# A change to a kernel

A Trainium2 kernel in raw Bass. Each change is traced through the code before it is run; then its result is given, and at the end why.

## The inputs

From the reference program:

~~~python
D_MODEL = 1024
BATCH = 1
SEQ = 256
DEPTH = 1
PLE_DIM = 256
D_POOL = 512
POOL_WINDOWS = (2, 4, 8, 16)
N_POOL_GROUPS = len(POOL_WINDOWS)
POOL_GROUP = D_POOL // N_POOL_GROUPS
D_ATTN = D_MODEL - D_POOL
N_HEADS = 8
HEAD_DIM = D_ATTN // N_HEADS
MOBA_BLOCK = 256
MOBA_TOPK = 3
Q_CHUNK = 32
NUM_BUCKETS = 32
MAX_DISTANCE = 128
D_FF = 2816
CONV_WIDTH = 3
EPS = 1e-6
D_IN = D_POOL + 3 * D_ATTN
DEPTH_2 = 2
N_MEM = 256
N_MIXERS = 3
HEAD_DIM_2 = 64
MIX_HEADS = 12
MIX_WIDTH = MIX_HEADS * HEAD_DIM_2
XA_HEADS = 4
XA_WIDTH = XA_HEADS * HEAD_DIM_2
OUT_IN = MIX_WIDTH + XA_WIDTH
ROPE_THETA = 500000.0
ROT_DIM = HEAD_DIM_2 // 4
LN_EPS = 1e-5
RMS_EPS = 1e-6
DEEPNORM_ALPHA = (2.0 * DEPTH_2) ** 0.25
DEEPNORM_BETA = (8.0 * DEPTH_2) ** -0.25
NSA_KV_HEADS = 4
NSA_GROUP = MIX_HEADS // NSA_KV_HEADS
NSA_KV_WIDTH = NSA_KV_HEADS * HEAD_DIM_2
CMP_LEN = 32
CMP_STRIDE = 16
CMP_HIDDEN = 128
SEL_BLOCK = 64
SEL_TOPK = 16
WINDOW = 512
NSA_QBLOCK = 32
MLA_Q_RANK = 256
def setup_inputs(seed=0):
    out = dict(first_inputs(seed))
    for name, value in second_inputs(seed + 1).items():
        if name != "x":
            out[name + "_2"] = value
    return out
def setup_inputs(seed=0):
    import zlib
    import numpy as np
    out = dict(_drawn_inputs(seed))
    spreads = {}
    factors = {'conv_b': 3.584,
     'nsa_cmp_pe_2': 6.227,
     'mla_q_norm_2': 8.0,
     'mla_kv_norm_2': 8.0,
     'moe_b_grp_2': 6.314,
     'moe_b_exp_2': 8.0}
    for name, (base, spread) in spreads.items():
        noise = np.random.default_rng([zlib.crc32(name.encode()), seed]).standard_normal(out[name].shape)
        drawn = base * np.exp(spread * noise) if base else spread * noise
        out[name] = __import__('jax').numpy.asarray(drawn.astype(out[name].dtype))
    for name, factor in factors.items():
        out[name] = (out[name] * factor).astype(out[name].dtype)
    return out
~~~

## The kernel

This version passes the check below. Parts that the changes do not touch are left out, as marked.

~~~python
from contextlib import ExitStack
import numpy as np
import concourse.bass as bass
from concourse import mybir
F32 = mybir.dt.float32
I32 = mybir.dt.int32
ALU = mybir.AluOpType
ACT = mybir.ActivationFunctionType
AX = mybir.AxisListType
T, D = 256, 1024
KC = 8
BIG = 1.0e30
DFF = 2816
NJ = DFF // 128
ALPHA = 4.0 ** 0.25
CAP = 64
NCMP = 15
TWO_PI_INV = float(np.float32(1.0 / (2.0 * np.pi)))
MAGIC = float(1.5 * 2.0 ** 23)
def two_pi_parts():
    parts, rest = [], 2.0 * np.pi
    for _ in range(4):
        m, e = np.frexp(rest)
        p = np.ldexp(np.floor(m * 512.0) / 512.0, e)
        parts.append(float(p))
        rest -= p
    return parts
def constants():
    ident = np.eye(128, dtype=np.float32)
    p = np.arange(128)[:, None]
    s = np.arange(256)[None, :]
    causal = np.where(s - 128 <= p, 0.0, BIG).astype(np.float32)
    j = np.arange(384)
    dist = 255 - j
    n = np.maximum(dist, 0)
    nf = np.maximum(n, 1).astype(np.float32)
    large = 16 + (np.log(nf / np.float32(16)) / np.float32(np.log(8.0)) * np.float32(16)).astype(np.int32)
    bucket = np.where(n < 16, n, np.minimum(large, 31))
    onehot = np.zeros((33, 384), np.float32)
    ok = dist >= 0
    onehot[bucket[ok], j[ok]] = -1.0
    onehot[32, ~ok] = BIG
    cnt = np.zeros((4, 16), np.float32)
    for g, w in enumerate((2, 4, 8, 16)):
        cnt[g] = np.float32(1.0) / np.minimum(np.arange(16) + 1, w).astype(np.float32)
    inv = np.concatenate([
        np.float32(500000.0) ** (-np.arange(0, 16, 2, dtype=np.float32) / np.float32(16)),
        np.float32(10000.0) ** (-np.arange(0, 32, 2, dtype=np.float32) / np.float32(32)),
    ]).astype(np.float32)
    end = np.arange(NCMP) * 16 + 31
    t = np.arange(256)
    cok = (end[None, :] <= t[:, None]).astype(np.float32).reshape(2, 128, NCMP).transpose(1, 0, 2)
    rank = np.array([4.0, 3.0, 2.0, 1.0], np.float32)
    row = np.concatenate([inv, cnt.reshape(-1), rank])
    row = np.broadcast_to(row, (128, row.size))
    return np.ascontiguousarray(np.concatenate(
        [ident, causal, np.ascontiguousarray(cok).reshape(128, 30), row, ident[::-1],
         (p < np.arange(128)[None, :]).astype(np.float32), np.ones((128, 128), np.float32),
         np.broadcast_to(np.arange(CAP, dtype=np.float32) - 1000.0, (128, CAP))], axis=1), np.float32), onehot
C_ID, C_MASK, C_COK, C_INV, C_CNT, C_RANK, C_FLIP, C_UP, C_ONE, C_IOTA = 0, 128, 384, 414, 438, 502, 506, 634, 762, 890
C_ALL = C_IOTA + CAP
class Queue:
    def __init__(self, sem, serial=False):
        self.sem, self.count, self.ops, self.seen = sem, 0, [], {}
        self.serial = serial
    def wait(self, *toks):
        for tok in toks:
            if tok is None:
                continue
            if isinstance(tok, list):
                self.wait(*tok)
                continue
            sem, n = tok
            if self.seen.get(sem.name, 0) < n:
                self.seen[sem.name] = n
                self.ops.append(("wait", sem, n))
    def do(self, fn, *toks, inc=True):
        self.wait(*toks)
        if self.serial and self.count:
            self.wait((self.sem, self.count))
        if not inc:
            self.ops.append(("op", fn, None, 0))
            return None
        self.count += 1
        self.ops.append(("op", fn, self.sem, 1))
        return (self.sem, self.count)
    def dma(self, fn, sem, *toks):
        self.wait(*toks)
        self.ops.append(("op", fn, sem, 16))
    def emit(self, eng, ops=None):
        for op in self.ops if ops is None else ops:
            if op[0] == "wait":
                eng.wait_ge(op[1], op[2])
            elif op[0] == "branch":
                n = eng.value_load(op[1], min_val=0, max_val=T)
                with eng.If(n <= CAP):
                    self.emit(eng, op[2])
                with eng.Else():
                    self.emit(eng, op[3])
            elif op[0] == "level":
# ... lines 101 to 108 left out
    def __init__(self, ap):
        self.ap, self.free = ap, []
        Place.made.append(self)
class Ring:
    def __init__(self, places):
        self.places, self.at = places, 0
    def take(self):
        p = self.places[self.at % len(self.places)]
        self.at += 1
        return p
def build(nc, ins, out, const, onehot, scratch):
    ctx = ExitStack()
    Place.made.clear()
    with ctx:
        def sb(name, shape, dt=F32):
            return ctx.enter_context(nc.sbuf_tensor(name, shape, dt))
        def sem(name):
            return ctx.enter_context(nc.semaphore(name))
        PE, V, S, G, SP = (Queue(sem(n)) for n in ("s_pe", "s_dve", "s_act", "s_pool", "s_sp"))
        G.serial = V.serial = S.serial = True
        banks = [Place(ctx.enter_context(nc.psum_tensor(f"ps{i}", [128, 512], F32))) for i in range(8)]
        work = Ring(banks[0:4])
        acc = banks[4:8]
        NSLOT = 5
# ... lines 133 to 139 left out
        def fetch(units):
            got = [stream(*u) for u in units]
            ahead.extend(got)
        def fork(count, tok, short, long):
# ... lines 144 to 165 left out
            join = []
            for k, q in enumerate(queues):
                two = [e[0][k] for e in ends]
                q.count = max(c for c, _, _ in two) + 1
                if q is SP:
                    q.count -= 1
                else:
                    for c, _, ops in two:
                        ops.append(("level", q.count - c))
                    join.append((q.sem, q.count))
                q.seen = {n: min(two[0][1][n], two[1][1][n]) for n in two[0][1] if n in two[1][1]}
                q.ops = start[k][2] + [("branch", count, two[0][2], two[1][2])]
            for p in Place.made:
                p.free = list(join)
            return join
        def stream(*parts):
            if ahead:
                return ahead.pop(0)
            sl = wring.take()
            for dst, src in parts:
                SP.dma(lambda e, d=dst(sl.ap), s=src: e.dma_start(d, s), sl.sem, sl.free)
                sl.n += 16
            sl.free = []
            return sl, (sl.sem, sl.n)
        def cols(w, kc, n0, n):
            return (lambda a: a[:, 0:kc * n].rearrange("p (c n) -> p c n", c=kc),
                    w[:, n0:n0 + n].rearrange("(c p) n -> p c n", p=128))
        def wview(sl, kc, n):
            return sl.ap[:, 0:kc * n].rearrange("p (c n) -> p c n", c=kc)
        x = sb("x", [128, 2, D])
        hT = sb("hT", [128, KC, T])
        yT = sb("yT", [128, KC, T])
        z = sb("z", [128, 2, D])
        cst = sb("cst", [128, C_ALL])
        colv = sb("colv", [128, 112])
        gains = [Place(sb(f"gain{i}", [128, D])) for i in range(2)]
        for i, g in enumerate(gains):
            g.sem, g.n = sem(f"s_g{i}"), 0
        arena = sb("arena", [128, 12360])
        Lb = Ring([Place(sb(f"L{i}", [128, 512])) for i in range(2)])
        Pb = Ring([Place(sb(f"P{i}", [128, 512])) for i in range(3)])
        Tb = Ring([Place(sb(f"PT{i}", [128, 512])) for i in range(3)])
        small = sb("small", [128, 1600])
        mkT = sb("mkT", [128, 2, 2, T])
        mv = sb("mv", [128, 2, 2, T])
        wge = sb("wge", [128, 2, KC, 20])
        bge = sb("bge", [128, 2, 20])
        w2c = sb("w2c", [128, 2, 64])
        ident = cst[:, C_ID:C_ID + 128]
        mask = cst[:, C_MASK:C_MASK + 256]
        cok = cst[:, C_COK:C_COK + 30].rearrange("p (t n) -> p t n", t=2)
        sm_at = [0]
        def sm(n):
            a = small[:, sm_at[0]:sm_at[0] + n]
            sm_at[0] += n
            return a
        ar_at = [0]
        def ar(n):
            a = arena[:, ar_at[0]:ar_at[0] + n]
            ar_at[0] += n
            assert ar_at[0] <= 12360
            return a
        G_MIX, G_FFN, PSC, QN, KN, CW, CB = 0, 8, 16, 20, 22, 23, 89
        s_x, s_cst, s_mem, s_small = sem("s_x"), sem("s_cst"), sem("s_mem"), sem("s_small")
        s_early, s_bias, s_out = sem("s_early"), sem("s_bias"), sem("s_out")
        ar_at[0] = 0
        mem = ar(2 * D).rearrange("p (t d) -> p t d", t=2)
        memT = ar(KC * T).rearrange("p (c t) -> p c t", c=KC)
        rows = ar(128)
        relx = ar(8)
# ... lines 236 to 255 left out
        NROWS = at
# ... lines 257 to 284 left out
        def gain(i, row):
            g = gains[i]
            SP.dma(lambda e, a=g.ap, r=row: e.dma_start(a[:, :], r.partition_broadcast(128)), g.sem, g.free)
            g.n += 16
            g.free = []
            return g, (g.sem, g.n)
        half_pow = sm(8)
        k_pow = G.do(lambda e: e.memset(half_pow, -0.5))
        def rsqrt(dst, src, eps, scale, tok):
            a = V.do(lambda e: e.tensor_scalar(dst, src, scale, eps, ALU.mult, ALU.add), tok)
            n = src.shape[-1]
            return G.do(lambda e: e.tensor_tensor(dst, dst, half_pow[:, 0:n], ALU.pow), a, k_pow)
# ... lines 297 to 299 left out
        flip = [0]
        def evac(dst, src, tok, scale=None, eng=None):
            if eng is None:
                flip[0] ^= 1
                eng = "S" if flip[0] else "V"
            if eng == "S":
                if scale is None:
                    return S.do(lambda e: e.copy(dst, src), tok)
                return S.do(lambda e: e.mul(dst, src, scale), tok)
            if scale is None:
                return V.do(lambda e: e.tensor_copy(dst, src), tok)
            return V.do(lambda e: e.tensor_scalar(dst, src, scale, None, ALU.mult), tok)
        def turn(src, dst, tok, gcol=None, dfree=()):
# ... lines 313 to 331 left out
        def rms_turn(src, tok, gcol, dst, dfree=()):
            for t in range(2):
                a = S.do(lambda e, t=t: e.activation(z[:, t, :], src[:, t, :], ACT.Square,
                                                     accum_out=sq[:, t:t + 1]), tok)
            r = rsqrt(rstd[:, 0:2], sq[:, 0:2], 1e-6, 1.0 / D, a)
            for t in range(2):
                k = V.do(lambda e, t=t: e.tensor_scalar(z[:, t, :], src[:, t, :], rstd[:, t:t + 1], None, ALU.mult), r)
            return turn(z, dst, k, gcol, dfree)
        def lin_tok(lT, ltok, kcs, w, n0, n, use):
            sl, wt = stream(cols(w, kcs, n0, n))
            wv = wview(sl, kcs, n)
            for t in range(2):
                bk = work.take()
                PE.wait(ltok, bk.free, wt)
                for k in range(kcs):
                    d = PE.do(lambda e, b=bk.ap, k=k, t=t: e.matmul(
# ... lines 348 to 352 left out
        def lin_feat(lT, ltok, kcs, w, n0, n, use):
            sl, wt = stream(cols(w, kcs, n0, n))
            wv = wview(sl, kcs, n)
            for c in range(n // 256):
                bk = work.take()
                PE.wait(ltok, bk.free, wt)
                for q in range(2):
                    for k in range(kcs):
# ... lines 361 to 366 left out
        def out_proj(lT, ltok, w, use):
            for hf in range(2):
                d = lin_tok(lT, ltok, KC, w, hf * 512, 512, lambda t, b, tok, hf=hf: use(t, hf, b, tok))
            return d
        def rms_add(g, gtok, ytoks, ss):
            a = V.do(lambda e: e.tensor_reduce(sq[:, 4:6], ss, AX.X, ALU.add), ytoks)
            r = rsqrt(rstd[:, 2:4], sq[:, 4:6], 1e-6, 1.0 / D, a)
            res = []
            for t in range(2):
                k = V.do(lambda e, t=t: e.scalar_tensor_tensor(
                    z[:, t, :], z[:, t, :], rstd[:, 2 + t:3 + t], g.ap[:, :], ALU.mult, ALU.mult), r, gtok)
                k2 = G.do(lambda e, t=t: e.tensor_tensor(x[:, t, :], x[:, t, :], z[:, t, :], ALU.add), k)
                res.append(k2)
            g.free = [k]
            return res
        ss4 = sm(4).rearrange("p (t h) -> p t h", t=2)
        def keep_sq(t, hf, b, tok):
            a = V.do(lambda e: e.tensor_copy(z[:, t, hf * 512:hf * 512 + 512], b[:, :]), tok)
            jk = Lb.take()
            k = S.do(lambda e: e.activation(jk.ap[:, :], z[:, t, hf * 512:hf * 512 + 512], ACT.Square,
                                            accum_out=ss4[:, t, hf:hf + 1]), a, jk.free)
            jk.free = [k]
            return k
        st = sm(24).rearrange("p (t h s) -> p t h s", t=2, h=2)
        mvv = sm(4).rearrange("p (t s) -> p t s", t=2)
        def add_stats(t, hf, b, tok):
            a = V.do(lambda e: e.scalar_tensor_tensor(
                z[:, t, hf * 512:hf * 512 + 512], x[:, t, hf * 512:hf * 512 + 512], ALPHA, b[:, :],
                ALU.mult, ALU.add), tok)
            V.do(lambda e: e.bn_stats(st[:, t, hf, :], z[:, t, hf * 512:hf * 512 + 512]), a)
            return a
# ... lines 398 to 490 left out
        def pair_jobs(heads, make):
            jobs = []
            for h in range(heads):
                for t in range(2):
                    j = make(h, t)
                    j.update(t=t, half=h % 2, pair=h // 2, first=(h % 2 == 0 and t == 0), last=(h % 2 == 1 and t == 1))
                    jobs.append(j)
            return jobs
        def msk(t):
            return (mask[:, 128:256], 128) if t == 0 else (mask[:, 0:256], 256)
        bk = work.take()
# ... lines 502 to 504 left out
        bk.free = [T_col]
# ... lines 506 to 529 left out
        T_trig = S.do(lambda e: e.activation(trig, trig, ACT.Sin), b1)
        def rope(x1, x2, k, lo, hi, heads, tmp, tok, p=128):
            n = hi - lo
            c, s = trig[0:p, 0, k, lo:hi], trig[0:p, 1, k, lo:hi]
# ... lines 534 to 544 left out
        bk = work.take()
# ... lines 546 to 548 left out
        bk.free = [k]
# ... lines 550 to 564 left out
        bk = work.take()
        d = PE.do(lambda e, b=bk.ap: e.transpose(b[:, 0:64], pes[0:64, :], ident[0:64, 0:64]), bk.free)
        T_peT = V.do(lambda e, b=bk.ap: e.tensor_copy(peT, b[:, 0:64]), d)
        bk.free = [T_peT]
# ... lines 569 to 575 left out
            def keep_k(c, b, tok, i=i):
                k = evac(mkT[:, i, :, :], b[:, :].rearrange("p (c t) -> p c t", c=2), tok)
                T_mk.append(k)
                return k
            def keep_v(t, b, tok, i=i):
                k = evac(mv[:, i, t, :], b[:, 0:256], tok)
                T_mk.append(k)
                return k
# ... lines 584 to 593 left out
        def keep(dst, key, scale=None):
            def use(c, b, tok):
                k = evac(dst[:, 2 * c:2 * c + 2, :], b[:, :].rearrange("p (c t) -> p c t", c=2), tok, scale)
                toks[key].append(k)
                return k
            return use
        lin_feat(hT, T_hT, KC, w_in, 512, 512, keep(qT, "q", -0.125))
        lin_feat(hT, T_hT, KC, w_in, 1024, 512, keep(kT, "k"))
        def keep_vt(t, b, tok):
            k = evac(vt[:, t, :], b[:, :], tok)
            toks["v"].append(k)
            return k
# ... lines 606 to 608 left out
        def moba(h, t):
            w = 128 * (t + 1)
            r, c = 64 * (h % 2), h // 2
            bt = btab[:, h, 128:256] if t == 0 else btab[:, h, :]
            return dict(S=[(qT[r:r + 64, c, t * 128:t * 128 + 128], kT[r:r + 64, c, 0:w], w, bt, None)],
                        v=[[vt[:, s, h * 64:h * 64 + 64] for s in range(2)]])
        def moba_out(p, b, tok):
            k = evac(yT[:, 4 + p, :], b[:, 0:256], tok)
            T_y.append(k)
            return k
# ... lines 619 to 641 left out
        def keep_y(t, hf, b, tok):
            k = keep_sq(t, hf, b, tok)
            yk.append(k)
            return k
# ... lines 646 to 648 left out
        ar_at[0] = 0
# ... lines 650 to 659 left out
        for u in range(NJ // 2):
# ... lines 661 to 666 left out
            for q in range(2):
                j = 2 * u + q
                bk = work.take()
                PE.wait(bk.free, wt, T_h2)
                for gv in range(2):
                    for k in range(KC):
# ... lines 673 to 690 left out
        bk = work.take()
# ... lines 692 to 696 left out
        bk.free = [T_pT]
        w_down = ins["w_down"][0]
        for u in range(6):
# ... lines 700 to 703 left out
            for c in range(n):
                j = 4 * u + c
                PE.wait(wt, T_f[j])
                if j == 0:
                    PE.wait(*[b.free for b in acc])
# ... lines 709 to 722 left out
        def keep_sg(t, hf, b, tok):
            k = S.do(lambda e: e.activation(sgm[:, t, hf * 512:hf * 512 + 512], b[:, :], ACT.Sigmoid), tok)
            return k
# ... lines 726 to 728 left out
        sl, wt = stream((lambda a: a[:, 0:2048].rearrange("p (c n) -> p c n", c=2),
                         ins["w_ple"][0].rearrange("(c p) n -> p c n", p=128)))
        wv = wview(sl, 2, 1024)
        for o in range(4):
            t, hf = o // 2, o % 2
            bk = work.take()
            PE.wait(bk.free, wt, T_pT)
            for k in range(2):
                d = PE.do(lambda e, b=bk.ap, k=k, t=t, hf=hf, wv=wv: e.matmul(
# ... lines 738 to 745 left out
        sl.free = [d]
        def cross(i, xqT, tok):
            def make(h, t):
                r, c = 64 * (h % 2), h // 2
                return dict(S=[(xqT[r:r + 64, c, t * 128:t * 128 + 128], mkT[r:r + 64, i, c, :], 256, None, None)],
                            v=[[mv[:, i, s, h * 64:h * 64 + 64] for s in range(2)]])
            def fin(p, b, tok2):
                k = evac(yT[:, 6 + p, :], b[:, 0:256], tok2)
                T_y.append(k)
                return k
            attention(pair_jobs(4, make), [*tok, *T_mk], fin)
        def turn_cols(src, c0, chunks, dst, tok, scale=None, step=128):
            res = []
            for c in range(0, chunks, 2):
# ... lines 760 to 784 left out
        def bc(a, n=4):
            return a.unsqueeze(2).broadcast_to([128, 2, n])
        def first_max(dst, src, mx, tok):
            a = V.do(lambda e: e.tensor_reduce(mx, src, AX.X, ALU.max), tok)
            a = V.do(lambda e: e.tensor_tensor(c4, src, bc(mx), ALU.is_equal), a)
            a = V.do(lambda e: e.tensor_tensor(c4, c4, rank, ALU.mult), a)
            a = V.do(lambda e: e.tensor_reduce(r2[4], c4, AX.X, ALU.max), a)
            return V.do(lambda e: e.tensor_tensor(dst, c4, bc(r2[4]), ALU.is_equal), a)
# ... lines 793 to 795 left out
        def moe(i, tok, after):
# ... lines 797 to 837 left out
            for col, rows_, l, t, first, last in ((0, 128, up, 0, True, True), (16, 128, one, 0, True, False),
                                                  (16, 128, up, 1, False, True), (32, 1, one[:, 0:1], 0, True, False),
                                                  (32, 1, one[:, 0:1], 1, False, True)):
                d = PE.do(lambda e, b=bk.ap, c=col, r=rows_, l=l, t=t, f=first, z_=last: e.matmul(
                    b[0:r, c:c + 16], l, pick[:, t, :, :].rearrange("p g j -> p (g j)"), start=f, stop=z_), inc=last)
            a = V.do(lambda e, b=bk.ap: e.tensor_reduce(most, b[0:1, 32:48], AX.X, ALU.max), d)
            T_most = V.do(lambda e: e.tensor_copy(most_i, most), a)
# ... lines 845 to 850 left out
            order.append(("d", 15))
            def unit(kind, ex):
                if kind == "d":
                    return [(lambda a: a[:, 0:4096].rearrange("p (c n) -> p c n", c=4),
                             ins["moe_w_down_2"][i, ex].rearrange("(c p) n -> p c n", p=128))]
                return [cols(ins["moe_w_gate_2" if kind == "g" else "moe_w_up_2"][i, ex], KC, 0, 512)]
            fetch([unit(*u) for u in order[:NSLOT]])
            todo = list(order)
            def weights(kind, ex):
                assert todo.pop(0) == (kind, ex)
                sl, wt = stream(*unit(kind, ex))
                return sl, wt, wview(sl, 4, 1024) if kind == "d" else wview(sl, KC, 512)
            def short():
                todo[:] = order
                ur, yb = Ring(banks[0:2]), banks[2:4]
                P4 = hT[:, :, :].rearrange("p c t -> p (c t)").rearrange("p (t e s) -> p t e s", t=2, e=16)
                Pg4 = z[:, :, :].rearrange("p t (e s) -> p t e s", e=16)
                kP = []
                for t in range(2):
                    io = cst[:, C_IOTA:C_IOTA + CAP].unsqueeze(1).broadcast_to([128, 16, CAP])
                    pt = pos[:, t * 16:t * 16 + 16].unsqueeze(2).broadcast_to([128, 16, CAP])
                    k = V.do(lambda e, t=t, io=io, pt=pt: e.tensor_tensor(P4[:, t], io, pt, ALU.is_equal), T_pos)
                    kP.append(k)
                for t in range(2):
                    gt = gate[:, t, :].unsqueeze(2).broadcast_to([128, 16, CAP])
                    kG = G.do(lambda e, t=t, gt=gt: e.tensor_tensor(Pg4[:, t], P4[:, t], gt, ALU.mult), kP)
                def gather(p):
                    xg = xgs.take()
                    ks = []
                    for hf in range(2):
                        bk = ur.take()
                        PE.wait(bk.free, kP)
                        for c in range(4):
                            for t in range(2):
                                d = PE.do(lambda e, b=bk.ap, c=c, t=t, kc=4 * hf + c: e.matmul(
                                    b[:, c * 128:c * 128 + 128], x[:, t, kc * 128:kc * 128 + 128],
                                    P4[:, t, 2 * p:2 * p + 2, :].rearrange("p e s -> p (e s)"),
                                    start=(t == 0), stop=(t == 1)), inc=(c == 3 and t == 1))
                        k = evac(xg.ap[:, hf * 512:hf * 512 + 512], bk.ap[:, :], [d, *xg.free])
                        bk.free = [k]
                        ks.append(k)
                    bk, bt = ur.take(), bts.take()
                    PE.wait(bk.free, kG)
                    for t in range(2):
                        d = PE.do(lambda e, b=bk.ap, t=t: e.transpose(
                            b[:, t * 128:t * 128 + 128], Pg4[:, t, 2 * p:2 * p + 2, :].rearrange("p e s -> p (e s)"),
                            ident), inc=(t == 1))
                    kb = evac(bt.ap, bk.ap[:, 0:256], [d, *bt.free])
                    bk.free = [kb]
                    return xg, ks, bt, kb
                def down(ex, hd, kh):
                    sl, wt, wv = weights("d", ex)
                    r = 64 * (ex % 2)
                    PE.wait(wt, kh)
                    if ex % 2 == 0:
                        PE.wait(yb[0].free, yb[1].free)
                    for hf in range(2):
                        for f in range(4):
                            d = PE.do(lambda e, hf=hf, f=f, r=r, wv=wv, hd=hd: e.matmul(
                                yb[hf].ap[r:r + 64, :], hd.ap[:, f * CAP:f * CAP + CAP], wv[:, f, hf * 512:hf * 512 + 512],
                                start=(f == 0), stop=(f == 3)), inc=(hf == 1 and f == 3))
                    sl.free, hd.free = [d], [d]
                    if ex % 2 == 0:
                        return None
                    ye = yes.take()
                    ks = []
                    for hf in range(2):
                        k = evac(ye.ap[:, hf * 512:hf * 512 + 512], yb[hf].ap[:, :], [d, *ye.free])
                        yb[hf].free = [k]
                        ks.append(k)
                    return ye, ks
                def scatter(p, ye, ky, bt, kb):
                    PE.wait(ky, kb)
                    if p == 0:
                        PE.wait(*[b.free for b in acc])
                    for o in range(4):
                        t, hf = o // 2, o % 2
                        d = PE.do(lambda e, o=o, t=t, hf=hf: e.matmul(
                            acc[o].ap[:, :], bt.ap[:, t * 128:t * 128 + 128], ye.ap[:, hf * 512:hf * 512 + 512],
                            start=(p == 0), stop=(p == 7)), inc=(o == 3))
                    ye.free, bt.free = [d], [d]
                got = {0: gather(0)}
                prev, back = None, None
                for ex in range(16):
                    p = ex // 2
                    xg, kx, bt, kb = got[p]
                    sg, gt_, wg = weights("g", ex)
                    su, ut_, wu = weights("u", ex)
                    bk, hd, tm = ur.take(), hds1.take(), tms1.take()
                    PE.wait(bk.free, kx)
                    for gv, wv, wt in ((0, wg, gt_), (1, wu, ut_)):
                        PE.wait(wt)
                        for f in range(4):
                            for k in range(KC):
                                c0 = k * 128 + (ex % 2) * CAP
                                d = PE.do(lambda e, b=bk.ap, gv=gv, f=f, k=k, wv=wv, c0=c0, xg=xg: e.matmul(
                                    b[:, (gv * 4 + f) * CAP:(gv * 4 + f) * CAP + CAP], wv[:, k, f * 128:f * 128 + 128],
                                    xg.ap[:, c0:c0 + CAP], start=(k == 0), stop=(k == KC - 1)),
                                    inc=(f == 3 and k == KC - 1))
                        (sg if gv == 0 else su).free = [d]
                    if ex % 2:
                        xg.free = [d]
                    a = S.do(lambda e, b=bk.ap, t=tm.ap: e.activation(t, b[:, 0:4 * CAP], ACT.Silu), d, tm.free)
                    a = V.do(lambda e, b=bk.ap, t=tm.ap, h=hd.ap: e.tensor_tensor(
                        h, t, b[:, 4 * CAP:8 * CAP], ALU.mult), a, hd.free)
                    tm.free, bk.free = [a], [a]
                    if ex % 2 and p + 1 < 8:
                        got[p + 1] = gather(p + 1)
                    if prev is not None:
                        y = down(*prev)
                        if back is not None:
                            scatter(*back)
                            back = None
                        if y is not None:
                            pp = prev[0] // 2
                            back = (pp, *y, *got[pp][2:4])
                    prev = (ex, hd, a)
                y = down(*prev)
                if back is not None:
                    scatter(*back)
                scatter(7, *y, *got[7][2:4])
                fetch(after)
            def long():
                todo[:] = order
                bk = work.take()
                PE.wait(bk.free)
                for t in range(2):
                    d = PE.do(lambda e, b=bk.ap, t=t: e.transpose(
                        b[0:16, t * 128:t * 128 + 128], gate[:, t, :], ident), inc=(t == 1))
                T_gT = V.do(lambda e, b=bk.ap: e.tensor_copy(gT[0:16, :], b[0:16, 0:256]), d)
                bk.free = [T_gT]
                def down(ex, hd, toks_h):
                    sl, wt, wv = weights("d", ex)
                    PE.wait(wt, *toks_h)
                    if ex == 0:
                        PE.wait(*[b.free for b in acc])
                    for f in range(4):
                        for o in range(4):
                            t, hf = o // 2, o % 2
                            d = PE.do(lambda e, o=o, t=t, hf=hf, f=f, wv=wv, hd=hd.ap: e.matmul(
                                acc[o].ap[:, :], hd[:, f * 256 + t * 128:f * 256 + t * 128 + 128],
                                wv[:, f, hf * 512:hf * 512 + 512], start=(ex == 0 and f == 0),
                                stop=(ex == 15 and f == 3)), inc=(f == 3 and o == 3))
                    sl.free = [d]
                    hd.free = [d]
                prev = None
                for ex in range(16):
                    hd = hds.take()
                    sg, gt_, wg = weights("g", ex)
                    su, ut_, wu = weights("u", ex)
                    bk = work.take()
                    d = PE.do(lambda e, b=bk.ap, ex=ex: e.matmul(
                        b[:, 0:256], ident[0:16, ex:ex + 1].broadcast_to([16, 128]), gT[0:16, :],
                        start=True, stop=True), bk.free, T_gT)
                    gbc = gbcs.take()
                    kb = S.do(lambda e, b=bk.ap, g=gbc.ap: e.copy(g, b[:, 0:256]), d, gbc.free)
                    bk.free = [kb]
                    toks_h = []
                    for f in range(4):
                        bk = work.take()
                        PE.wait(bk.free, gt_, ut_)
                        for gv, wv in ((0, wg), (1, wu)):
                            for k in range(KC):
                                d = PE.do(lambda e, b=bk.ap, gv=gv, wv=wv, k=k, f=f: e.matmul(
                                    b[:, gv * 256:gv * 256 + 256], wv[:, k, f * 128:f * 128 + 128], hT[:, k, :],
                                    start=(k == 0), stop=(k == KC - 1)), inc=(gv == 1 and k == KC - 1))
                        tm = tms.take()
                        a = S.do(lambda e, b=bk.ap, t=tm.ap: e.activation(t, b[:, 0:256], ACT.Silu), d, tm.free)
                        a = V.do(lambda e, b=bk.ap, t=tm.ap: e.tensor_tensor(t, t, b[:, 256:512], ALU.mult), a)
                        bk.free = [a]
                        k = G.do(lambda e, t=tm.ap, g=gbc.ap, h=hd.ap, f=f: e.tensor_tensor(
                            h[:, f * 256:f * 256 + 256], t, g, ALU.mult), a, kb, hd.free)
                        tm.free = [k]
                        toks_h.append(k)
                    gbc.free = [k]
                    sg.free = su.free = [d]
                    if prev is not None:
                        down(*prev)
                    prev = (ex, hd, toks_h)
                down(*prev)
                fetch(after)
# ... lines 1032 to 1041 left out
        ar_at[0] = 0
        NP = 2600
# ... lines 1044 to 1058 left out
            def keep_pj(t, b, tok, c=c, n=n):
                k = evac(pj[:, t, c * 512:c * 512 + n], b[:, 0:n], [tok, *T_ar])
                pv.append(k)
                return k
# ... lines 1063 to 1087 left out
        for kv in range(2):
# ... lines 1089 to 1092 left out
            b2 = [work.take(), work.take()]
            PE.wait(wt, T_kc, b2[0].free, b2[1].free)
            for l in range(32):
                for hf in range(2):
# ... lines 1097 to 1119 left out
        bk = work.take()
# ... lines 1121 to 1125 left out
        bk.free = [T_kcT]
        pc = [ar(180).rearrange("p (h n) -> p h n", h=12) for _ in range(2)]
# ... lines 1128 to 1160 left out
        for c in range(6):
            bk = work.take()
            PE.wait(bk.free, T_pc)
            for q in range(4):
                h, t = 2 * c + q // 2, q % 2
                d = PE.do(lambda e, b=bk.ap, q=q, h=h, t=t: e.transpose(
                    b[0:NCMP, q * 128:q * 128 + 128], pc[t][:, h, :], ident), inc=(q == 3))
            T_PcT = evac(PcT2[c][0:NCMP, :, :],
                         bk.ap[0:NCMP, :].rearrange("p (h t) -> p h t", h=2), d)
            bk.free = [T_PcT]
            pv.append(T_PcT)
        def nsa(h, t):
            mk, w = msk(t)
            r, c, kv = 64 * (h % 2), h // 2, h // 3
            q = qT2[r:r + 64, c, t * 128:t * 128 + 128]
            return dict(
                S=[(q, ksT[r:r + 64, kv + 1 - h % 2, 0:w], w, mk, sgt[:, t, 3 * h + 1:3 * h + 2]),
                   (q, kwT[r:r + 64, kv + 1 - h % 2, 0:w], w, mk, sgt[:, t, 3 * h + 2:3 * h + 3])],
                v=[[pj[:, s, 1536 + kv * 64:1536 + kv * 64 + 64] for s in range(2)],
                   [pj[:, s, 2048 + kv * 64:2048 + kv * 64 + 64] for s in range(2)]],
                extra=[(kcm[1][0:NCMP, kv, :], PcT[h][0:NCMP, t * 128:t * 128 + 128])])
        def mix_out(p, b, tok):
            k = evac(yT[:, p, :], b[:, 0:256], tok)
            T_y.append(k)
            return k
        V.wait(T_gate)
        attention(pair_jobs(12, nsa), [*T_q, *T_ks, *T_kw, *pv, *T_cm, *T_kc], mix_out)
        cross(0, xqT, T_xq)
        def join(i):
            def use(t, hf, b, tok):
                return add_stats(t, hf, b, tok)
            out_proj(yT, list(T_y), ins["w_out_2"][i], use)
            return layer_norm(i, 0)
        T_xa = join(0)
        T_mixed = list(T_xa)
        ar_at[0] = 0
        hds = Ring([Place(ar(1024)) for _ in range(2)])
        gbcs = Ring([Place(ar(256)) for _ in range(2)])
        tms = Ring([Place(ar(256)) for _ in range(3)])
        gT = ar(256)
        ar_at[0] = 0
        xgs = Ring([Place(ar(1024)) for _ in range(2)])
        bts = Ring([Place(ar(256)) for _ in range(3)])
        yes = Ring([Place(ar(1024)) for _ in range(2)])
        hds1 = Ring([Place(ar(256)) for _ in range(2)])
        tms1 = Ring([Place(ar(256)) for _ in range(2)])
        w_m = ins["mla_w_in_2"][0]
        u_uq = (lambda a: a[:, 0:2304].rearrange("p (c n) -> p c n", c=2),
                ins["mla_w_uq_2"][0].rearrange("(c p) n -> p c n", p=128))
        u_ukv = (lambda a: a[:, 0:1536], ins["mla_w_ukv_2"][0])
        T_xb = moe(0, T_xa, [[cols(w_m, KC, 0, 512)], [cols(w_m, KC, 512, 160)], [u_uq], [u_ukv],
                             [cols(ins["w_out_2"][1], KC, 0, 512)]])
        T_y.clear()
        T_xT = turn(x, hT, T_xb)
        ar_at[0] = 0
        pm = ar(2 * 672).rearrange("p (t n) -> p t n", t=2)
        cqT = ar(2 * T).rearrange("p (c t) -> p c t", c=2)
        ckT = ar(T).rearrange("p (c t) -> p c t", c=1)
        xqT2 = ar(2 * T).rearrange("p (c t) -> p c t", c=2)
        qks = [Place(ar(768).rearrange("p (t h d) -> p t h d", t=2, h=4)) for _ in range(2)]
        trq = [ar(64).rearrange("p (h d) -> p h d", h=4) for _ in range(4)]
        vm = ar(2 * 768).rearrange("p (t h d) -> p t h d", t=2, h=12)
        qT3 = ar(12 * T).rearrange("p (h t) -> p h t", h=12)
        kT3 = ar(12 * T).rearrange("p (h t) -> p h t", h=12)
        assert ar_at[0] <= 12360
        pv2 = []
        for n0, n in ((0, 512), (512, 160)):
            def keep_pm(t, b, tok, n0=n0, n=n):
                k = evac(pm[:, t, n0:n0 + n], b[:, 0:n], [tok, *T_xb])
                pv2.append(k)
                return k
            lin_tok(hT, T_xT, KC, w_m, n0, n, keep_pm)
        sqm = sm(4).rearrange("p (n t) -> p n t", n=2)
        rsm = sm(4).rearrange("p (n t) -> p n t", n=2)
        jk = Lb.take()
        S.wait(jk.free)
        for t in range(2):
            for n, (c0, w) in enumerate(((0, 256), (256, 128))):
                a = S.do(lambda e, t=t, n=n, c0=c0, w=w: e.activation(
                    jk.ap[:, 0:w], pm[:, t, c0:c0 + w], ACT.Square, accum_out=sqm[:, n, t:t + 1]), pv2)
        jk.free = [a]
        r0 = rsqrt(rsm[:, 0, :], sqm[:, 0, :], 1e-6, 1.0 / 256, a)
# ... lines 1243 to 1252 left out
        bk = work.take()
# ... lines 1254 to 1260 left out
        bk.free = [k]
        T_cq.append(k)
        bk = work.take()
# ... lines 1264 to 1269 left out
        bk.free = [k]
# ... lines 1271 to 1321 left out
        def mla(h, t):
            mk, w = msk(t)
            return dict(S=[(qT3[0:96, h, t * 128:t * 128 + 128], kT3[0:96, h, 0:w], w, mk, None)],
                        v=[[vm[:, s, h, :] for s in range(2)]])
# ... lines 1326 to 1334 left out
        def _(e):
            SP.emit(e)
        @block.tensor
        def _(e):
            PE.emit(e)
        @block.vector
        def _(e):
            V.emit(e)
        @block.scalar
        def _(e):
            S.emit(e)
        @block.gpsimd
        def _(e):
            G.emit(e)
_INS = ["x", "p", "rel_bias", "g_mix_pre", "g_mix_post", "g_ffn_pre", "g_ffn_post", "w_in", "w_pool", "pool_scale",
# ... lines 1350 to 1353 left out
def kernel(**inputs):
# ... lines 1355 to 1360 left out
    def give(name, a):
        arrays[name] = a
        return nc.dram_tensor(name, a.shape, _mybir.dt.from_np(a.dtype), kind="ExternalInput").ap()
    for name in _INS:
        args[name] = give(f"in_{name}", _np.ascontiguousarray(inputs[name]))
    cst, onehot = constants()
    cst_d, oh_d = give("const_rows", cst), give("const_onehot", onehot)
    scratch = nc.dram_tensor("bias_rows", (8, 384), F32, kind="Internal").ap()
    out = nc.dram_tensor("out", (1, T, D), F32, kind="ExternalOutput").ap()
# ... lines 1370 to 1373 left out
~~~

## The check

Each version is built for the chip and then run in the instruction-level simulator with its race detector on. The run must end, and the outputs must be finite and agree with the reference within bounds. A version can fail by a data race, a semaphore race, a deadlock, NaN or inf, wrong values, a read of memory that it has not written, or a refusal by the build. The simulator fills memory that was never written with NaN and refuses most reads of bytes that still belong to an earlier tile.

## Change 1, to the kernel above

~~~diff
--- before.py
+++ after.py
@@ -3,6 +3,7 @@
 import concourse.bass as bass
 from concourse import mybir
 F32 = mybir.dt.float32
+F32R = mybir.dt.float32r
 I32 = mybir.dt.int32
 ALU = mybir.AluOpType
 ACT = mybir.ActivationFunctionType
@@ -56,9 +57,11 @@
     return np.ascontiguousarray(np.concatenate(
         [ident, causal, np.ascontiguousarray(cok).reshape(128, 30), row, ident[::-1],
          (p < np.arange(128)[None, :]).astype(np.float32), np.ones((128, 128), np.float32),
-         np.broadcast_to(np.arange(CAP, dtype=np.float32) - 1000.0, (128, CAP))], axis=1), np.float32), onehot
+         np.broadcast_to(np.arange(CAP, dtype=np.float32) - 1000.0, (128, CAP)),
+         np.concatenate([np.eye(CAP)] * 2)], axis=1), np.float32), onehot
 C_ID, C_MASK, C_COK, C_INV, C_CNT, C_RANK, C_FLIP, C_UP, C_ONE, C_IOTA = 0, 128, 384, 414, 438, 502, 506, 634, 762, 890
-C_ALL = C_IOTA + CAP
+C_TWO = C_IOTA + CAP
+C_ALL = C_TWO + CAP
 class Queue:
     def __init__(self, sem, serial=False):
         self.sem, self.count, self.ops, self.seen = sem, 0, [], {}
@@ -201,6 +204,10 @@
         gains = [Place(sb(f"gain{i}", [128, D])) for i in range(2)]
         for i, g in enumerate(gains):
             g.sem, g.n = sem(f"s_g{i}"), 0
+        with ExitStack() as same:
+            xgr = [same.enter_context(nc.sbuf_tensor(f"xgr{i}", [128, 2048], F32R)) for i in range(2)]
+            whr = [same.enter_context(nc.sbuf_tensor(f"whr{i}", [128, 2, 512], F32R)) for i in range(3)]
+            wlr = [same.enter_context(nc.sbuf_tensor(f"wlr{i}", [128, 2, 512], F32R)) for i in range(3)]
         arena = sb("arena", [128, 12360])
         Lb = Ring([Place(sb(f"L{i}", [128, 512])) for i in range(2)])
         Pb = Ring([Place(sb(f"P{i}", [128, 512])) for i in range(3)])
@@ -876,6 +883,7 @@
                     kG = G.do(lambda e, t=t, gt=gt: e.tensor_tensor(Pg4[:, t], P4[:, t], gt, ALU.mult), kP)
                 def gather(p):
                     xg = xgs.take()
+                    v = xg.ap.rearrange("p (e k h s) -> p h k e s", e=2, k=KC, h=2)
                     ks = []
                     for hf in range(2):
                         bk = ur.take()
@@ -886,7 +894,14 @@
                                     b[:, c * 128:c * 128 + 128], x[:, t, kc * 128:kc * 128 + 128],
                                     P4[:, t, 2 * p:2 * p + 2, :].rearrange("p e s -> p (e s)"),
                                     start=(t == 0), stop=(t == 1)), inc=(c == 3 and t == 1))
-                        k = evac(xg.ap[:, hf * 512:hf * 512 + 512], bk.ap[:, :], [d, *xg.free])
+                        b4 = bk.ap[:, :].rearrange("p (c e s) -> p c e s", c=4, e=2)
+                        part = [[v[:, h, 4 * hf:4 * hf + 4, ee, :] for h in range(2)] for ee in range(2)]
+                        for ee, (hi, lo) in enumerate(part):
+                            k = S.do(lambda e, hi=hi, b4=b4, ee=ee: e.copy(hi, b4[:, :, ee, :]), d, xg.free)
+                        V.wait(k)
+                        for ee, (hi, lo) in enumerate(part):
+                            k = V.do(lambda e, hi=hi, lo=lo, b4=b4, ee=ee: e.tensor_tensor(
+                                lo, b4[:, :, ee, :], hi.bitcast(F32), ALU.subtract))
                         bk.free = [k]
                         ks.append(k)
                     bk, bt = ur.take(), bts.take()
@@ -898,8 +913,29 @@
                     kb = evac(bt.ap, bk.ap[:, 0:256], [d, *bt.free])
                     bk.free = [kb]
                     return xg, ks, bt, kb
+                parts, dn, cut = [], {}, [0]
+                def split():
+                    ex, r = divmod(cut[0], 8)
+                    if ex == 16:
+                        return
+                    kind, j = "gu"[r // 4], r % 4
+                    cut[0] += 1
+                    if r == 0 and ex >= 2:
+                        dn[ex - 2] = weights("d", ex - 2)
+                    if j == 0:
+                        now[:] = weights(kind, ex)
+                    sl, wt, wv = now
+                    pc = pieces.take()
+                    hi, lo = pc.ap
+                    src = wv[:, 2 * j:2 * j + 2, :]
+                    a = S.do(lambda e: e.copy(hi[:, :, :], src), wt, pc.free)
+                    k = V.do(lambda e: e.tensor_tensor(lo[:, :, :], src, hi[:, :, :].bitcast(F32), ALU.subtract), a, wt)
+                    if j == 3:
+                        sl.free = [k]
+                    parts.append((pc, k))
+                now = []
                 def down(ex, hd, kh):
-                    sl, wt, wv = weights("d", ex)
+                    sl, wt, wv = dn.pop(ex) if ex in dn else weights("d", ex)
                     r = 64 * (ex % 2)
                     PE.wait(wt, kh)
                     if ex % 2 == 0:
@@ -929,45 +965,58 @@
                             acc[o].ap[:, :], bt.ap[:, t * 128:t * 128 + 128], ye.ap[:, hf * 512:hf * 512 + 512],
                             start=(p == 0), stop=(p == 7)), inc=(o == 3))
                     ye.free, bt.free = [d], [d]
+                prev = None
+                for _ in range(3):
+                    split()
                 got = {0: gather(0)}
-                prev, back = None, None
                 for ex in range(16):
                     p = ex // 2
                     xg, kx, bt, kb = got[p]
-                    sg, gt_, wg = weights("g", ex)
-                    su, ut_, wu = weights("u", ex)
-                    bk, hd, tm = ur.take(), hds1.take(), tms1.take()
-                    PE.wait(bk.free, kx)
-                    for gv, wv, wt in ((0, wg, gt_), (1, wu, ut_)):
-                        PE.wait(wt)
-                        for f in range(4):
-                            for k in range(KC):
-                                c0 = k * 128 + (ex % 2) * CAP
-                                d = PE.do(lambda e, b=bk.ap, gv=gv, f=f, k=k, wv=wv, c0=c0, xg=xg: e.matmul(
-                                    b[:, (gv * 4 + f) * CAP:(gv * 4 + f) * CAP + CAP], wv[:, k, f * 128:f * 128 + 128],
-                                    xg.ap[:, c0:c0 + CAP], start=(k == 0), stop=(k == KC - 1)),
-                                    inc=(f == 3 and k == KC - 1))
-                        (sg if gv == 0 else su).free = [d]
+                    raw = []
+                    for gv in range(2):
+                        bk = ur.take()
+                        PE.wait(bk.free, kx)
+                        for j in range(4):
+                            pc, kp = parts.pop(0)
+                            PE.wait(kp)
+                            for q in range(2):
+                                c0 = (ex % 2) * 1024 + (2 * j + q) * 128
+                                for w in pc.ap:
+                                    d = PE.do(lambda e, b=bk.ap, xg=xg.ap, c0=c0, w=w, q=q, f=(j == 0 and q == 0
+                                              and w is pc.ap[0]), z_=(j == 3 and q == 1 and w is pc.ap[1]): e.matmul(
+                                        b[:, :], xg[:, c0:c0 + 128], w[:, q, :], start=f, stop=z_),
+                                        inc=(q == 1 and w is pc.ap[1]))
+                            pc.free = [d]
+                            if gv == 0 or j == 0:
+                                split()
+                        r = (Lb, Pb)[gv].take()
+                        k = evac(r.ap[:, :], bk.ap[:, :], [d, *r.free], eng="SV"[gv])
+                        bk.free = [k]
+                        raw.append((r, k))
                     if ex % 2:
                         xg.free = [d]
+                    for _ in range(3):
+                        split()
+                    y = down(*prev) if prev is not None else None
+                    bk, hd, tm = ur.take(), hds1.take(), tms1.take()
+                    PE.wait(bk.free)
+                    for gv, (r, k) in enumerate(raw):
+                        PE.wait(k)
+                        for f in range(4):
+                            d = PE.do(lambda e, b=bk.ap, o=(gv * 4 + f) * CAP, r=r.ap, f=f: e.matmul(
+                                b[:, o:o + CAP], r[:, f * 128:f * 128 + 128], cst[:, C_TWO:C_TWO + CAP],
+                                start=True, stop=True), inc=(f == 3))
+                        r.free = [d]
                     a = S.do(lambda e, b=bk.ap, t=tm.ap: e.activation(t, b[:, 0:4 * CAP], ACT.Silu), d, tm.free)
                     a = V.do(lambda e, b=bk.ap, t=tm.ap, h=hd.ap: e.tensor_tensor(
                         h, t, b[:, 4 * CAP:8 * CAP], ALU.mult), a, hd.free)
                     tm.free, bk.free = [a], [a]
                     if ex % 2 and p + 1 < 8:
                         got[p + 1] = gather(p + 1)
-                    if prev is not None:
-                        y = down(*prev)
-                        if back is not None:
-                            scatter(*back)
-                            back = None
-                        if y is not None:
-                            pp = prev[0] // 2
-                            back = (pp, *y, *got[pp][2:4])
+                    if y is not None:
+                        scatter(p - 1, *y, *got[p - 1][2:4])
                     prev = (ex, hd, a)
                 y = down(*prev)
-                if back is not None:
-                    scatter(*back)
                 scatter(7, *y, *got[7][2:4])
                 fetch(after)
             def long():
@@ -1198,10 +1247,11 @@
         gbcs = Ring([Place(ar(256)) for _ in range(2)])
         tms = Ring([Place(ar(256)) for _ in range(3)])
         gT = ar(256)
-        ar_at[0] = 0
-        xgs = Ring([Place(ar(1024)) for _ in range(2)])
+        ar_at[0] = 10240
+        xgs = Ring([Place(a[:, :]) for a in xgr])
+        pieces = Ring([Place(a) for a in zip(whr, wlr)])
         bts = Ring([Place(ar(256)) for _ in range(3)])
-        yes = Ring([Place(ar(1024)) for _ in range(2)])
+        yes = Ring([Place(yT[:, 4 * i:4 * i + 4, :].rearrange("p c t -> p (c t)")) for i in range(2)])
         hds1 = Ring([Place(ar(256)) for _ in range(2)])
         tms1 = Ring([Place(ar(256)) for _ in range(2)])
         w_m = ins["mla_w_in_2"][0]
~~~

### Trace

1. Hunks in order.
- Adds the name `F32R`.
- Appends a doubled 64-wide identity to the constants. `C_TWO` = 954, `C_ALL` = 1018, and `cst` grows by 256 B per partition.
- Inside `with ExitStack() as same`: `xgr` 2×2048, `whr` 3×1024 and `wlr` 3×1024 words in F32R, released before `arena` is allocated.
- `gather` writes hi and lo parts into `xg`.
- New `split()`; `down` takes its weights from `dn`.
- The expert loop uses two `ur` banks for raw products, `Lb`/`Pb` for evacuation and a third bank for a fold through `C_TWO`. Scatter order changes.
- Arena offsets start at 10240, and `yes` moves into `yT`.

2. Constants. `np.concatenate([np.eye(CAP)] * 2)` is [128, 64] and follows the 64 iota columns at 890..953, so it occupies 954..1017. The width agrees with `C_ALL`.

3. Space in words: x, hT, yT, z and the gains are 10240; cst 1018; colv 112; arena 12360; L, P and T 4096; small 1600; mkT and mv 2048; wge, bge and w2c 488. The total is 31962 words, or 127848 B. Five weight slots of at least 4096 words are 81920 B, giving 209768 B. The Trainium skill gives about 208 KiB usable. That leaves about 3,000 B, less whatever the left-out lines hold. The growth is 256 B.

4. Aliasing. The released tensors total 4096 + 3072 + 3072 = 10240 words. `arena` is allocated next, so a stack-like allocator lays them over arena words 0..10239. The arena users then start at 10240: bts 768, hds1 512 and tms1 512 end at 12032, under 12360. Nothing in the short branch overlaps those tensors. Whether the builder accepts operands of a released tensor is not printed. Each byte is written and read under the same F32R name within the branch, so no read depends on the arena name.

5. Do old readers of arena 0..10239 race with the first splits? Beyond what serial S adds, the first split copies on S wait only for `wt` and for `pc.free`, which is empty in the first call. They sit in a branch selected by a count derived from `T_most`. That follows the PE pick matmuls, which follow attention and `out_proj`. The wait inside `fork` is left out, but `value_load` of the count needs it. Engine users of NSA data feed those PE results. After the join, `keep_pm` waits `T_xb`. The second call has MLA data there, up to word 12096, in the same relation.

6. Does anything live across the call sit above the old short-branch end of 5888? The MLA block rewrites up to 12096 right after the first call, so no longer-lived data can be there. The location of `gate`, `pos` and `pick` is in left-out lines.

7. Weight order. The old calls give g0 u0 g1 u1 d0 g2 u2 d1 … g15 u15 d14 d15, and the assertion demands that. In `split`, `r == 0 and ex >= 2` takes d(ex-2) before g(ex): g0 u0 g1 u1, d0 g2 u2, …, d13 g15 u15. Then `down(14)` finds nothing in `dn` and calls `weights("d", 14)`, and d15 follows. The sequences match if `dn` is filled before each `down`.

8. Split counts. Three run before the loop. Each expert adds 4 (gv 0), 1 (gv 1, j 0) and 3 afterwards, so 8. Before `down` in trip ex, the cut is 8(ex+1)+3: 19 in trip 1, which includes expert 2's r = 0, so `dn[0]` exists. In trip 15 the cut stops at 128 and split returns. `parts` holds 3 at trip start, stays at 3 through gv 0 and j 0 of gv 1, then falls to 2, 1, 0 and is refilled to 3. No pop meets an empty list.

9. Piece slots. Split n uses slot n mod 3, last held by piece n-3. In gv 0, piece n-3 is consumed and `pc.free = [d]` is set just before split n. The three trailing splits come after all eight pieces are freed. S waits `pc.free`, and V's write of `lo` waits S's token. PE waits `kp`, V's token, which covers both.

10. Streaming slots. With five slots, g2 takes g0's and u2 takes u0's, both freed at their j == 3 splits. d1 takes g1's and g3 takes u1's. u3 takes d0's, requested at cut 28 in trip 3; `down(0)` set that slot's free in trip 1. d14 takes g14's and d15 takes u14's. The final `fetch(after)` uses d13, g15, u15, d14 and d15, all released. The V token at j == 3 also covers earlier S reads, because V waits `a`, S is serial, and V is serial. The next DMA increment on that slot's semaphore follows both waiters of `wt`.

11. Deadlock? Every new wait names a token already issued in trace order, SP's DMA waits included, so no cycle forms. `down` sits before the current Silu but waits for the previous expert's `a`, not the current one's.

12. Gather layout. `xg` is (e k h s) with strides 1024, 128, 64, 1. `v[:, h, 4hf:4hf+4, ee, :]` is [128, 4, 64], matching `b4[:, :, ee, :]`. S writes both hi parts. `V.wait(k)` on the last S token then orders V's two subtractions, and serial S covers the first copy. The bank is read by S first and V later, so no concurrent bank access occurs. V has one PSUM input and one SBUF input, which the Trainium skill's PSUM page permits.

13. Expert matmul. Column start (ex%2)·1024 + (2j+q)·128 picks k = 2j+q with hi in columns 0..63 and lo in 64..127. The moving operand `w[:, q, :]` is [128, 512], so the output is exactly one bank. Both operands are F32R. Start is only j 0, q 0, hi; stop is j 3, q 1, lo. Each bank has one group at a time. Rows 0..63 hold hi·w and rows 64..127 hold lo·w, where w is whi + wlo.

14. Fold. `r[:, f*128:...]` transposed times the doubled identity gives features on partitions and row s plus row s+64. It lands at (gv·4+f)·64, where Silu and the multiply read it. Eight single-matmul groups share the bank: a later start clears bits, not data, so finished columns remain.

15. PSUM ring. gv 0 and gv 1 take the two banks; each is freed by its evacuation, and the fold bank waits `bk.free`. Gather takes three more with waits. `Lb` and `Pb` entries carry their frees, replaced by the fold's PE token. Whether `fork` restores frees for `long` is left out; `long` uses neither ring.

16. `yes` in `yT`. The earlier readers are `out_proj` matmuls. The evacuation waits for a later PE token, and matmuls complete in order. Later `yT` writers come behind PE tokens after the scatters. `scatter(p - 1, ...)` at even ex matches prev = 2p-1. Only two `bt` places are live against a ring of three.

17. Values. hi plus a rounded lo keeps nearly fp32 precision, and all four products are included. Closures in `split` bind per-call locals, and the loop lambdas bind defaults; neither picks up a late value.

18. No fault follows from the printed lines. The riskiest access is the F32R storage under `arena`. Its ordering rests on the `T_most` branch and `pc.free = [d]`; its legality rests on the builder tolerating released tensors. Tight space and unseen router buffers are lesser risks. The forecast is a pass.

Verdict before the run: it passes the check (chance of passing: 77 in 100).

### Result

The version passed the check.

## Why change 1 passed

A near version failed with a data race:

~~~text
PsumBankConflict: PSUM bank conflict (core 0): DVE READ(ps0) and the earlier Activation READ(ps0) both use PSUM bank 0, partitions 0-31, and nothing orders them: the earlier instruction is Activation instruction #249 and engine DVE is only synchronized with Activation instructions through #248.
Prior Instruction I-12502 : ACT TensorCopy wait:S[s_act]>=211 out=[dt.float32r@xgr0_set+1024:[[2048, 128], [128, 4], [1, 64]]] in=[dt.float32@ps0_set+64:[[512, 128], [128, 4], [1, 64]]]  update:S[s_act]++1
[cut]
~~~

From that version to this one:

~~~diff
--- before.py
+++ after.py
@@ -896,9 +896,11 @@
                                     start=(t == 0), stop=(t == 1)), inc=(c == 3 and t == 1))
                         b4 = bk.ap[:, :].rearrange("p (c e s) -> p c e s", c=4, e=2)
-                        for ee in range(2):
-                            hi, lo = (v[:, h, 4 * hf:4 * hf + 4, ee, :] for h in range(2))
+                        part = [[v[:, h, 4 * hf:4 * hf + 4, ee, :] for h in range(2)] for ee in range(2)]
+                        for ee, (hi, lo) in enumerate(part):
                             k = S.do(lambda e, hi=hi, b4=b4, ee=ee: e.copy(hi, b4[:, :, ee, :]), d, xg.free)
+                        V.wait(k)
+                        for ee, (hi, lo) in enumerate(part):
                             k = V.do(lambda e, hi=hi, lo=lo, b4=b4, ee=ee: e.tensor_tensor(
-                                lo, b4[:, :, ee, :], hi.bitcast(F32), ALU.subtract), k)
+                                lo, b4[:, :, ee, :], hi.bitcast(F32), ALU.subtract))
                         bk.free = [k]
                         ks.append(k)
~~~

The easiest place to break is the split of a gathered PSUM bank. `S.do(... e.copy(hi, b4[:, :, ee, :]), d, xg.free)` reads the bank on ScalarE, and the subtraction `lo, b4[:, :, ee, :], hi.bitcast(F32)` reads the same bank on VectorE. The two `ee` halves are different columns of one bank, across the same partitions.

This version issues both copies first and then `V.wait(k)`, where `k` is the token of the `ee=1` copy. S is serial, so that token also covers the `ee=0` copy. Both subtractions therefore follow both ScalarE reads. `bk.free = [k]` then carries the last V token, and V is serial too.

The near version gave each subtraction only its own copy's token. Its message names the ACT copy with input `ps0_set+64` and output `xgr0_set+1024`, which is the `ee=1` copy, as #249. DVE was synchronized only through #248, so the DVE reader is likely the `ee=0` subtraction; the cut message does not print its operands. Data dependence was satisfied there, but bank exclusion was not.

The rule is stated by the message and by the Trainium skill's PSUM page: two engines must not access one bank and quadrant at once, reads against reads included. The page reports error 1004 and mostly wrong data for such reads. The near version on a chip: not run.

The trace in hindsight. The forecast was right. Step 12 decided it: it puts both ScalarE reads before both VectorE reads through `V.wait(k)` and serial S, exactly the order the near version lacks. One slip stands in step 1: it gives the fold a third bank, but `ur` is `Ring(banks[0:2])`, so the fold takes the third turn of a ring of two banks and must wait for that bank's evacuation, as step 15 says. The recount agrees on strides 1024, 128, 64 and 1, on cut 19 before `down` in trip 1, and on 128 splits in all.

Step 18 ranked another access as riskiest, although the near version's run shows the bank reads were the delicate point. Steps 5 and 15 leaned on left-out lines of `fork`, step 3 on a slot size of at least 4096 words that is not printed, and step 4 left the builder's tolerance open. The pass settles that the build accepts the kernel and its space, and that the simulator found no race on this run; it settles nothing about a chip.

To carry over. When one evacuation of a PSUM bank is replaced by reads on both ScalarE and VectorE, check that every read of one engine is ordered against every read of the other over the whole bank and quadrant, not merely that each half's data dependence has a wait.
